# A change to a kernel

A Trainium2 kernel in Tile. Each change is traced through the code before it is run; then its result is given, and at the end why.

## The inputs

From the reference program:

~~~python
D_MODEL = 1024
BATCH = 1
SEQ = 2048
DEPTH = 1
DEC_BATCH = 8
DEC_SEQ = 8
PAST_LEN = 16384
PAGE_SIZE = 128
RET_HEADS = 4
RET_DK = 128
RET_DV = 128
RET_QK_W = RET_HEADS * RET_DK
RET_V_W = RET_HEADS * RET_DV
RET_CHUNK = 128
ROPE_BASE = 10000.0
SSM_W = D_MODEL // 2
SSM_GROUP = 16
SSM_GROUPS = SSM_W // SSM_GROUP
SSM_STATE = 64
DT_MIN = 1e-3
DT_MAX = 1e-1
D_FF = 4 * D_MODEL
N_BRANCH = 2
EPS = 1e-6
IN_SPLITS = (RET_QK_W, 2 * RET_QK_W, 2 * RET_QK_W + RET_V_W, 2 * RET_QK_W + 2 * RET_V_W,
             2 * RET_QK_W + 2 * RET_V_W + SSM_W, 2 * RET_QK_W + 2 * RET_V_W + SSM_W + D_MODEL)
IN_COLS = 2 * RET_QK_W + 2 * RET_V_W + SSM_W + N_BRANCH * D_MODEL
kernel_name = 'retnet_s5_gated_hybrid_step'
~~~

The reference program's inputs, by name, type and shape:

~~~text
x_prompt: float32 [1, 2048, 1024]
x_sample: float32 [8, 8, 1024]
c_prompt: float32 [1, 1024]
c_sample: float32 [8, 1024]
state_ret: float32 [1, 8, 4, 128, 128]
state_ssm_re: float32 [1, 8, 32, 64]
state_ssm_im: float32 [1, 8, 32, 64]
w_ada: float32 [1, 1024, 6144]
b_ada: float32 [1, 6144]
norm1_g: float32 [1, 1024]
norm2_g: float32 [1, 1024]
w_in: float32 [1, 1024, 4608]
ssm_lambda_re: float32 [1, 32, 64]
ssm_lambda_im: float32 [1, 32, 64]
ssm_log_dt: float32 [1, 32]
ssm_b_re: float32 [1, 32, 64, 16]
ssm_b_im: float32 [1, 32, 64, 16]
ssm_c_re: float32 [1, 32, 16, 64]
ssm_c_im: float32 [1, 32, 16, 64]
ssm_d: float32 [1, 32, 16]
w_glu: float32 [1, 512, 512]
w_br: float32 [1, 512, 1024]
w_bs: float32 [1, 512, 1024]
w_out: float32 [1, 1024, 1024]
w_up: float32 [1, 1024, 4096]
w_down: float32 [1, 4096, 1024]
norm_f_g: float32 [1024]
~~~

## The kernel

This version passes the check below. Parts that the changes do not touch are left out, as marked.

~~~python
import math
from contextlib import ExitStack
import numpy as np
import concourse.bass as bass
import concourse.tile as tile
from concourse import mybir
from concourse._compat import with_exitstack
F32 = mybir.dt.float32
F32R = mybir.dt.float32r
I32 = mybir.dt.int32
AF = mybir.ActivationFunctionType
ALU = mybir.AluOpType
AX = mybir.AxisListType
P = 128
D = 1024
SB = 512
NSB = 4
SS = 1
H = 4
G = 32
EPS = 1e-6
RING, RAW = 5, 2
ADA_W = 6 * D
SPLITS = dict(q=0, k=512, v=1024, g=1536, u=2048, gr0=2560, gr1=3072, gs0=3584, gs1=4096)
# ... lines 25 to 62 left out
def raw_ap(t, offset, ap):
    return bass.AP(tensor=t.tensor, offset=t.offset + offset, ap=ap)
class Layer:
    def __init__(self, tc, es, i, o):
        self.tc, self.nc, self.i, self.o = tc, tc.nc, i, o
        pool = lambda name, bufs, **k: es.enter_context(tc.tile_pool(name=name, bufs=bufs, **k))
        self.const = pool("const", 1)
        self.up = pool("units", 16)
        self.ring = pool("ring", RING)
        self.raw = pool("raw", RAW)
        self.w2 = pool("w2", 6)
        self.w4 = pool("w4", 2)
        self.sm = pool("sm", 12)
        self.dram = pool("dram", 1, space=bass.MemoryType.DRAM)
        self.pd = pool("pd", 4, space=bass.MemoryType.PSUM)
        self.pm = pool("pm", 4, space=bass.MemoryType.PSUM)
        self.fillers = []
    def unit(self, name, dt=F32, shape=(P, 4, 512)):
        return self.up.tile(list(shape), dt, tag="u", name=name)
    def work(self, name, shape, dt=F32):
        n = int(np.prod(shape[1:]))
        assert n <= 1024
        if n <= 512:
            return self.w2.tile(list(shape), dt, tag="w2", name=name)
        return self.w4.tile(list(shape), dt, tag="w4", name=name)
    def small(self, name, n, p=P):
        return self.sm.tile([p, n], F32, tag="s", name=name)
    def bank(self, name, shape):
        return self.pm.tile(list(shape), F32, tag="pm", name=name)
    def spawn(self, gen, wait=0):
        f = [gen, wait]
        self.fillers.append(f)
        if not wait:
            self.step(f)
        return f
    def step(self, f):
        try:
            f[1] = next(f[0]) or 1
        except StopIteration:
            self.fillers.remove(f)
    def tick(self):
        for f in list(self.fillers):
            f[1] -= 1
            if f[1] <= 0:
                self.step(f)
    def finish(self, *fs):
        while any(f in self.fillers for f in fs):
            self.tick()
    def views(self, name):
        i = self.i
        if name[:3] == "ada":
            w, c0, nk = i["w_ada"], 512 * int(name[3:]), 8
        elif name in SPLITS:
            w, c0, nk = i["w_in"], SPLITS[name], 8
        elif name == "glu":
            w, c0, nk = i["w_glu"], 0, 4
        elif name[:2] in ("br", "bs"):
            w, c0, nk = i["w_" + name[:2]], 512 * int(name[2]), 4
        elif name[:2] == "wo":
            w, c0, nk = i["w_out"], 512 * int(name[2]), 8
        elif name[:2] == "up":
            w, c0, nk = i["w_up"], 512 * int(name[2]), 8
        else:
            g, h = int(name[2]), "ab".index(name[3])
            w, c0, nk = i["w_down"][:, 512 * g:512 * g + 512, :], 512 * h, 4
        w = w[0].rearrange("(k p) n -> p k n", p=P)
        return [w[:, 2 * u:2 * u + 2, c0:c0 + 512] for u in range(nk // 2)]
    def plan(self, names):
        self.names = list(names)
        self.stream = [(n, v) for n in names for v in self.views(n)]
        self.fetched, self.split, self.used = 0, 0, 0
        self.rawq, self.wq = {}, {}
        self.at = 0
    def fetch(self):
        if self.fetched < len(self.stream):
            t = self.raw.tile([P, 2, 512], F32, name="wraw")
            self.nc.sync.dma_start(t, self.stream[self.fetched][1])
            self.rawq[self.fetched] = t
            self.fetched += 1
    def refill(self):
        nc = self.nc
        if self.split < len(self.stream):
            raw = self.rawq.pop(self.split)
            hi = self.ring.tile([P, 2, 512], F32R, name="whi")
            lo = self.ring.tile([P, 2, 512], F32R, name="wlo")
            nc.scalar.activation(hi, raw, AF.Copy)
            nc.gpsimd.tensor_sub(lo, raw, hi)
            self.wq[self.split] = (hi, lo)
            self.split += 1
        self.fetch()
    def weight(self, name):
        assert self.stream[self.used][0] == name, (self.stream[self.used][0], name)
        self.used += 1
        return self.wq.pop(self.used - 1)
    def block(self, name, kind, src, evac=None, sample=None, order="k"):
        nc = self.nc
        assert self.names[self.at] == name, (self.names[self.at], name)
        self.at += 1
        nu = sum(1 for n, _ in self.stream[self.used:self.used + 4] if n == name)
        nk = 2 * nu
        if order != "jd":
            banks = [self.pd.tile([P, 512], F32, tag="pd", name=f"pd_{name}") for _ in range(4)] if kind else []
            sb = self.bank(f"ps_{name}", [P, 512]) if sample else None
        def products(k, j, w, kk, cols):
            hi, lo = w
            if kind == "T":
                a = slice(j * P, j * P + P)
                xh, xl = src(k, j)
                xh, xl = xh[:, cols], xl[:, cols]
                mm = [(hi[:, kk, a], xh), (hi[:, kk, a], xl), (lo[:, kk, a], xh)]
            else:
                xh, xl = src(k, j)
                mm = [(xh, hi[:, kk]), (xh, lo[:, kk]), (xl, hi[:, kk])]
            for z, (a, b) in enumerate(mm):
                nc.tensor.matmul(banks[j][:, cols], a, b, start=(k == 0 and z == 0),
                                 stop=(k == nk - 1 and z == 2))
        def sample_products(k, w, kk):
            st = sample[0](k)
            m = st.shape[-1]
            for z in range(2):
                nc.tensor.matmul(sb[:m], st, w[z][:, kk], start=(k == 0 and z == 0),
                                 stop=(k == nk - 1 and z == 1))
        full = slice(0, 512)
        due = getattr(self, "due", False)
        if order == "k":
            for u in range(nu):
                w = self.weight(name)
                for j in range(4 if kind else 0):
                    for kk in range(2):
                        products(2 * u + kk, j, w, kk, full)
                    if u == nu - 1:
                        evac(j, banks[j])
                    if due and j == 0:
                        self.refill()
                        due = False
                    self.tick()
                if sample:
                    for kk in range(2):
                        sample_products(2 * u + kk, w, kk)
                    if u == nu - 1:
                        self.spawn(sample[1](sb))
                    if kind is None:
                        if due:
                            self.refill()
                        self.tick()
                due = True
            self.due = due
            return
        ws = [self.weight(name) for u in range(nu)]
        if due:
            self.refill()
        self.due = False
        if order == "jd":
            ws += [self.weight(name[:3] + "b") for _ in range(2)]
            self.at += 1
            for j in range(4):
                for d in range(2):
                    bk = self.pd.tile([P, 512], F32, tag="pd", name=f"pd_{name}")
                    for u in range(nu):
                        for kk in range(2):
                            xh, xl = src(2 * u + kk, j)
                            hi, lo = ws[2 * d + u]
                            for z, (a, w) in enumerate(((xh, hi[:, kk]), (xh, lo[:, kk]), (xl, hi[:, kk]))):
                                nc.tensor.matmul(bk, a, w, start=(u + kk + z == 0), stop=(2 * u + kk + z == 5))
                        if u == nu - 1:
                            evac(j, bk, d)
                        self.tick()
                        if j == 3 and not sample:
                            self.refill()
            if sample:
                for d in range(2):
                    sb = self.bank(f"ps_{name}", [P, 512])
                    for u in range(nu):
                        for kk in range(2):
                            for z in range(2):
                                nc.tensor.matmul(sb, sample[0](2 * u + kk), ws[2 * d + u][z][:, kk],
                                                 start=(u + kk + z == 0), stop=(u + kk + z == 3))
                        self.tick()
                        self.refill()
                    self.spawn(sample[1](sb, d))
            return
        if order == "j":
            for j in range(4):
                for u in range(nu):
                    for kk in range(2):
                        products(2 * u + kk, j, ws[u], kk, full)
                    if u == nu - 1:
                        evac(j, banks[j])
                    self.tick()
                    if j == 3 and not sample:
                        self.refill()
        else:
            for h in range(2):
                for u in range(nu):
                    for j in range(4):
                        for kk in range(2):
                            products(2 * u + kk, j, ws[u], kk, slice(256 * h, 256 * h + 256))
                        if h and u == nu - 1:
                            evac(j, banks[j])
                        if j % 2:
                            self.tick()
                    if h and not sample:
                        self.refill()
        if sample:
            for u in range(nu):
                for kk in range(2):
                    sample_products(2 * u + kk, ws[u], kk)
                self.tick()
                self.refill()
            self.spawn(sample[1](sb))
    def rsqrt(self, v, n, p=P):
        nc = self.nc
        y = self.small("y", n, p)
        t = self.small("t", n, p)
        nc.vector.tensor_scalar(y.bitcast(I32), v.bitcast(I32), -0.5, 1597463007.0, op0=ALU.mult, op1=ALU.add)
        for _ in range(3):
            nc.vector.tensor_mul(t, v, y)
            nc.vector.tensor_mul(t, t, y)
            nc.vector.tensor_scalar(t, t, -0.5, 1.5, op0=ALU.mult, op1=ALU.add)
            nc.vector.tensor_mul(y, y, t)
        return y
    def row_rstd(self, x, p=P):
        nc = self.nc
        ss = self.small("ss", 2, p)
        for h in range(2):
            junk = self.work("junk", [p, 512])
            nc.scalar.activation(junk, x[:, 512 * h:512 * h + 512], AF.Square, accum_out=ss[:, h:h + 1])
        yield 1
        v = self.small("v", 1, p)
        nc.vector.tensor_scalar(v, ss[:, 0:1], ss[:, 1:2], 1.0 / D, op0=ALU.add, op1=ALU.mult)
        nc.vector.tensor_scalar(v, v, EPS, None, op0=ALU.add)
        return self.rsqrt(v, 1, p)
    def now(self, gen):
        while True:
            try:
                next(gen)
            except StopIteration as e:
                return e.value
    def norm_t(self, x, s, b, hh, hl, j, xn=None):
        nc = self.nc
        r = yield from self.row_rstd(x)
        if xn is None:
            xn = self.work("xn", [P, D])
        nc.vector.tensor_scalar(xn, x, r, None, op0=ALU.mult)
        yield 2
        pts = []
        for q in range(2):
            pt = self.bank("pt", [P, 4, P])
            for a in range(4):
                k = 4 * q + a
                nc.tensor.transpose(pt[:, a], xn[:, k * P:k * P + P], self.ident)
            pts.append(pt)
        yield 1
        for q in range(2):
            self.norm_out(pts[q], q, s, b, hh, hl, j)
            yield 1
    def norm_out(self, pt, q, s, b, hh, hl, j):
        nc = self.nc
        m = self.work("m", [P, 4, P])
        for a in range(4):
            k = 4 * q + a
            nc.vector.tensor_scalar(m[:, a], pt[:, a], s[:, k:k + 1], b[:, k:k + 1], op0=ALU.mult, op1=ALU.add)
        c = slice(j * P, j * P + P)
        nc.scalar.activation(hh[q][:, :, c], m, AF.Copy)
        nc.gpsimd.tensor_sub(hl[q][:, :, c], m, hh[q][:, :, c])
    def norm_sample(self, x, s, b, st):
        nc = self.nc
        r = yield from self.row_rstd(x, 64)
        xn = self.work("xn", [64, D])
        nc.vector.tensor_scalar(xn, x, r, None, op0=ALU.mult)
        yield 2
        pt = self.bank("pt", [P, 8, 8, 8])
        for k in range(8):
            nc.tensor.transpose(pt[:, k], xn[:, k * P:k * P + P], self.ident[:64, :64])
        yield 1
        m = self.work("m", [P, 8, 8, 8])
        nc.vector.tensor_mul(m, pt, s[:, :, None, 1:9].to_broadcast([P, 8, 8, 8]))
        nc.vector.tensor_add(m, m, b[:, :, None, 1:9].to_broadcast([P, 8, 8, 8]))
        self.split_sample(st, m.rearrange("p k t b -> p k (t b)"))
    def split_sample(self, st, m):
        nc = self.nc
        nc.scalar.activation(st[:, :, 0:64], m, AF.Copy)
        nc.vector.tensor_sub(st[:, :, 64:P], m, st[:, :, 0:64])
    def sample_t(self, x, n, name):
        pt = self.bank(name, [P, n, 64])
        for k in range(n):
            self.nc.tensor.transpose(pt[:, k], x[:, k * P:k * P + P], self.ident[:64, :64])
        return pt
    def sample_sum(self, sb):
        t = self.work("st", [64, 512])
        self.nc.scalar.activation(t, sb[64:P], AF.Copy)
        self.nc.vector.tensor_add(t, t, sb[0:64])
        return t
    def setup(self):
        nc, i = self.nc, self.i
        cst = self.const
        V = nc.vector
        dma = nc.sync.dma_start
        self.c = c = cst.tile([P, C_N], F32, name="cpk")
        cc = self.work("cc", [9, D])
        dma(cc[0:1], i["c_prompt"])
        dma(cc[1:9], i["c_sample"])
        dma(c, i["cpk"])
        self.ident = c[:, C_ID:C_ID + P]
        self.mask = c[:, C_MASK:C_MASK + P]
        self.modd = self.dram.tile([9, ADA_W], F32, name="modd")
        self.usc = self.dram.tile([512, 512], F32, name="usc")
        self.usc2 = self.dram.tile([512, 64], F32, name="usc2")
        self.ysc = self.dram.tile([512, 512], F32, name="ysc")
        self.ysc2 = self.dram.tile([512, 64], F32, name="ysc2")
        self.s5c = self.dram.tile([8, P, 2048], F32, name="s5c")
        self.modT = cst.tile([P, 48, 9], F32, name="modT")
        self.s1 = cst.tile([P, 8, 9], F32, name="s1")
        self.s2 = cst.tile([P, 8, 9], F32, name="s2")
        self.gT = cst.tile([P, 2, 8], F32, name="gT")
        self.R = cst.tile([P, H, P], F32, name="R")
        self.cT = cst.tile([P, 8, 41], F32R, name="cT")
        s5 = self.s5_setup()
        next(s5)
        gn = self.work("gn", [16, P])
        dma(gn[0:8], i["norm1_g"].rearrange("o (k p) -> (o k) p", p=P))
        dma(gn[8:16], i["norm2_g"].rearrange("o (k p) -> (o k) p", p=P))
        wa = [self.unit("wa") for _ in range(8)]
        wv = i["w_ada"][0].rearrange("(k p) n -> p k n", p=P)
        def load(n):
            for a in range(2):
                dma(wa[2 * n + a], wv[:, 4 * a:4 * a + 4, 512 * n:512 * n + 512])
        load(0)
        ba = self.unit("ba", shape=(9, 2048))
        dma(ba, raw_ap(i["b_ada"], 0, [[0, 9], [1, 2048]]))
        load(1)
        xu = [self.unit("x0", shape=(P, 2, D)) for _ in range(2)]
        for j in range(2):
            self.x_rows(xu[0][:, j], 0, j)
        load(2)
        load(3)
        for j in range(2, 4):
            self.x_rows(xu[1][:, j - 2], 0, j)
        for _ in range(RAW):
            self.fetch()
        th = self.work("th", [9, D])
        nc.scalar.activation(th, cc, AF.Tanh, scale=0.5)
        V.scalar_tensor_tensor(th, th, 1.0, cc, op0=ALU.add, op1=ALU.mult)
        V.tensor_scalar(th, th, 0.5, None, op0=ALU.mult)
        pt = self.bank("pt", [P, 8, 9])
        for k in range(8):
            nc.tensor.transpose(pt[:, k], th[:, k * P:k * P + P], self.ident[:9, :9])
        pg = self.bank("pg", [P, 16])
        nc.tensor.transpose(pg, gn, self.ident[:16, :16])
        z = self.work("z", [P, 8, 41])
        V.memset(z, 0.0)
        V.tensor_copy(self.cT, z)
        V.tensor_copy(z[:, :, 0:9], pt)
        nc.scalar.activation(self.cT[:, :, 0:9], z[:, :, 0:9], AF.Copy)
        V.tensor_sub(self.cT[:, :, 32:41], z[:, :, 0:9], self.cT[:, :, 0:9])
        V.tensor_copy(self.gT.rearrange("p a k -> p (a k)"), pg)
        V.memset(self.R, 0.0)
        for _ in range(4):
            next(s5)
        self.hh = [self.unit("hh", F32R) for _ in range(2)]
        self.hl = [self.unit("hl", F32R) for _ in range(2)]
        s, bs = self.s1[:, :, 0], self.modT[:, 0:8, 0]
        pts = {}
        for n in range(4):
            pa = self.pd.tile([P, 512], F32, tag="pd", name=f"ps_ada{n}")
            for k in range(8):
                nc.tensor.matmul(pa[:9], z[:, k, 0:9], wa[2 * n + k // 4][:, k % 4], start=(k == 0), stop=(k == 7))
            if n in (1, 2):
                j = n - 1
                x = xu[0][:, j]
                r = self.now(self.row_rstd(x))
                V.tensor_scalar(x, x, r, None, op0=ALU.mult)
                for q in range(2):
                    pts[j, q] = self.bank("pt", [P, 4, P])
                    for a in range(4):
                        k = 4 * q + a
                        nc.tensor.transpose(pts[j, q][:, a], x[:, k * P:k * P + P], self.ident)
            self.mod_out(n, pa[0:9], ba[:, 512 * n:512 * n + 512])
            if n == 3:
                self.scales(n)
            elif n == 0:
                next(s5)
            else:
                next(s5)
        for j in range(2):
            for q in range(2):
                self.norm_out(pts[j, q], q, s, bs, self.hh, self.hl, j)
        for _ in range(RING):
            self.refill()
        for j in range(2, 4):
            self.spawn(self.norm_t(xu[1][:, j - 2], s, bs, self.hh, self.hl, j, xu[1][:, j - 2]))
        self.late_setup = s5
    def mod_out(self, n, p, bias):
        nc = self.nc
        t = self.work("mt", [9, 512])
        nc.vector.tensor_add(t, p, bias)
        if n in (4, 5, 10, 11):
            nc.sync.dma_start(self.modd[:, 512 * n:512 * n + 512], t)
        pt = self.pd.tile([P, 4, 9], F32, tag="pd", name="ptm")
        for a in range(4):
            nc.tensor.transpose(pt[:, a], t[:, a * P:a * P + P], self.ident[:9, :9])
        nc.vector.tensor_copy(self.modT[:, 4 * n:4 * n + 4], pt)
    def scales(self, n):
        V = self.nc.vector
        s, o, g = (self.s1, 8, 0) if n == 3 else (self.s2, 32, 1)
        V.tensor_scalar(s, self.modT[:, o:o + 8], 1.0, None, op0=ALU.add)
        V.tensor_mul(s, s, self.gT[:, g, :, None].to_broadcast([P, 8, 9]))
    def ada(self, n):
        nc, i = self.nc, self.i
        def evac(sb):
            t = self.work("mt", [9, 512])
            bi = self.work("bi", [9, 512])
            nc.sync.dma_start(bi, raw_ap(i["b_ada"], 512 * n, [[0, 9], [1, 512]]))
            nc.scalar.activation(t, sb[32:41], AF.Copy)
            yield 2
            nc.vector.tensor_add(t, t, bi)
            nc.vector.tensor_add(t, t, sb[0:9])
            if n in (4, 5, 10, 11):
                nc.sync.dma_start(self.modd[:, 512 * n:512 * n + 512], t)
            yield 1
            pt = self.bank("pt", [P, 4, 9])
            for a in range(4):
                nc.tensor.transpose(pt[:, a], t[:, a * P:a * P + P], self.ident[:9, :9])
            yield 1
            nc.vector.tensor_copy(self.modT[:, 4 * n:4 * n + 4], pt)
            if n == 9:
                self.scales(n)
        self.block(f"ada{n}", None, None, sample=(lambda k: self.cT[:, k], evac))
    def mod_row(self, t, n, p=P):
        if p == P:
            src = raw_ap(self.modd, n * D, [[0, P], [1, D]])
        else:
            src = raw_ap(self.modd, ADA_W + n * D, [[0, 8], [ADA_W, 8], [1, D]])
        self.nc.sync.dma_start(t, src)
    def s5_setup(self):
        nc, i = self.nc, self.i
        cst = self.const
        V = nc.vector
        self.cs5 = cs5 = cst.tile([P, 5, G], F32, name="cs5")
        self.carry = cst.tile([P, G], F32, name="carry")
        self.g0 = cst.tile([P, G], F32, name="g0")
        W = self.unit("s5w", shape=(P, 32, 64))
        cnt = [0]
        def new():
            cnt[0] += 1
            return W[:, cnt[0] - 1]
        lam = self.work("lam", [G, 4, 64])
        for a, nm in ((0, "ssm_lambda_re"), (2, "ssm_lambda_im")):
            nc.sync.dma_start(lam[:, a], i[nm][0])
            nc.sync.dma_start(lam[:, a + 1], i[nm][0])
        ldt = new()[:, 0:G]
        nc.sync.dma_start(ldt, raw_ap(i["ssm_log_dt"], 0, [[0, P], [1, G]]))
        bc = self.unit("s5bc", shape=(P, 4, G, 16))
        Bb, Bs, Cn, Cs = (bc[:, a] for a in range(4))
        for a, (x0, x1) in ((0, ("ssm_b_re", "ssm_b_im")), (1, ("ssm_b_im", "ssm_b_re"))):
            nc.sync.dma_start(bc[0:64, a], i[x0][0].rearrange("g p m -> p g m"))
            nc.sync.dma_start(bc[64:P, a], i[x1][0].rearrange("g p m -> p g m"))
        cc = self.unit("s5cc", shape=(P, 4, 2, 2, 64))
        for a, (x0, x1) in ((0, ("ssm_c_re", "ssm_c_im")), (1, ("ssm_c_im", "ssm_c_re"))):
            for h, nm in ((0, x0), (1, x1)):
                nc.sync.dma_start(cc[:, :, a, h], i[nm][0].rearrange("(f g) m p -> (g m) f p", f=4))
        dcol = cst.tile([P, G], F32, name="dcol")
        for a in range(8):
            nc.sync.dma_start(dcol[16 * a:16 * a + 16], i["ssm_d"][0].rearrange("g m -> m g"))
        yield
        V.memset(self.carry, 0.0)
        V.memset(self.g0, 0.0)
        pl = self.bank("pl", [P, 2, G])
        for a in range(2):
            nc.tensor.transpose(pl[:, a], lam[:, 2 * a:2 * a + 2].rearrange("g a p -> g (a p)"), self.ident[:G, :G])
        l2 = new()
        V.tensor_copy(l2, pl.rearrange("p a g -> p (a g)"))
        lr, li = l2[:, 0:G], l2[:, G:64]
        for a, dst in ((0, Cn), (1, Cs)):
            pc = self.bank("pc", [P, 4, P])
            for f in range(4):
                nc.tensor.transpose(pc[:, f], cc[:, f, a].rearrange("q h p -> q (h p)"), self.ident)
            nc.scalar.activation(dst.rearrange("p g m -> p (g m)"), pc.rearrange("p f q -> p (f q)"), AF.Copy)
        nc.gpsimd.tensor_scalar(Cn[64:P], Cn[64:P], -1.0, None, op0=ALU.mult)
        yield
        LOG2E, L1, L2 = 1.4426950408889634, 0.693145751953125, 1.4286068203094173e-06
        def expm1(x, n):
# ... lines 545 to 561 left out
        dt, _ = expm1(ldt, G)
# ... lines 563 to 569 left out
        yield
        qf, r, z, s, v, s2 = (new() for _ in range(6))
        qi = new().bitcast(I32)
        V.tensor_scalar(qf, th2, 1.0 / (2 * math.pi), None, op0=ALU.mult)
# ... lines 574 to 581 left out
        V.tensor_scalar(r, r, 0.125, None, op0=ALU.mult)
        V.tensor_mul(z, r, r)
        V.tensor_scalar(s, z, -1.0 / math.factorial(11), None, op0=ALU.mult)
        for d in (9, 7, 5, 3):
            sg = 1.0 if d in (5, 9) else -1.0
            V.scalar_tensor_tensor(s, s, sg / math.factorial(d), z, op0=ALU.add, op1=ALU.mult)
        V.scalar_tensor_tensor(s, s, 1.0, r, op0=ALU.add, op1=ALU.mult)
        V.tensor_scalar(v, z, -1.0 / math.factorial(12), None, op0=ALU.mult)
        for d in (10, 8, 6, 4, 2):
            sg = 1.0 if d in (2, 6, 10) else -1.0
            V.scalar_tensor_tensor(v, v, sg / math.factorial(d), z, op0=ALU.add, op1=ALU.mult)
        yield
        for _ in range(3):
            V.tensor_scalar(z, v, -1.0, 1.0, op0=ALU.mult, op1=ALU.add)
            V.tensor_mul(s2, s, s)
            V.tensor_scalar(v, s2, 2.0, None, op0=ALU.mult)
            V.scalar_tensor_tensor(s, s, 2.0, z, op0=ALU.mult, op1=ALU.mult)
        co = new()
# ... lines 600 to 603 left out
        t, x, d, f = new(), new(), new(), new()
        lo = slice(0, G)
        V.tensor_mul(x[:, lo], em[:, lo], co[:, lo])
        V.tensor_sub(x[:, lo], x[:, lo], v[:, lo])
# ... lines 608 to 733 left out
    def s5(self, b, pace=6):
        nc = self.nc
        V = nc.vector
        smp = b == SS
        W = 72 if smp else 64
# ... lines 739 to 741 left out
        if smp:
# ... lines 743 to 746 left out
            XS = hs[:, 256:512].rearrange("p (g b) -> p g b", b=8)
# ... lines 748 to 757 left out
        def step(st, UT):
# ... lines 759 to 764 left out
            C, S = (pk[:, 1536 + 256 * a:1792 + 256 * a].rearrange("p (g c) -> p g c", g=4) for a in range(2))
# ... lines 766 to 773 left out
            Y = UT[:, 4 * st4:4 * st4 + 4]
            X = px[:, :, 0:64]
# ... lines 776 to 805 left out
        UT = []
        for half in range(2):
# ... lines 808 to 860 left out
    def retention(self, b, q, k, v, g, rh, rl):
        nc = self.nc
        V = nc.vector
        c = self.c
        sp = lambda t, n: t[:, n * P:n * P + P]
        def chunk(n):
            R = self.R
# ... lines 868 to 914 left out
    def head_rstd(self, sq, od, od2, p):
        V = self.nc.vector
        ms = self.small("ms", H, p)
        V.tensor_reduce(ms, sq[:p], axis=AX.X, op=ALU.add)
        V.tensor_mul(ms, ms, od2)
        V.tensor_scalar(ms, ms, EPS, None, op0=ALU.add)
        f = self.rsqrt(ms, H, p)
        V.tensor_mul(f, f, od)
        return f
    def retention_sample(self, z, st):
        nc = self.nc
        V = nc.vector
# ... lines 927 to 948 left out
        qn, kn, vn, gn = (V3(z[:, a]) for a in range(4))
        V.tensor_mul(vn, vn, c[:, C_SVD:C_SVD + H, None].to_broadcast([64, H, P]))
        yield 2
        ps = self.bank("pss", [64, H, 64])
        for h in range(H):
            nc.tensor.matmul(ps[:, h], kT[:, h], qT[:, h], start=True, stop=True)
        yield 1
        V.tensor_mul(ib, ps, c[:, None, C_SMASK:C_SMASK + 64].to_broadcast([64, H, 64]))
        pi = self.bank("pis", [P, H, 8, 8])
        rts = {}
        def load(b):
            rts[b] = self.work("rt", [P, 2, H, P])
            nc.sync.dma_start(rts[b][:, 0], self.i["state_ret"][0, b].rearrange("h d e -> d h e"))
        load(0)
        for b in range(8):
            R0, R1 = rts[b][:, 0], rts[b][:, 1]
            km = self.work("km", [64, H, P])
            nc.gpsimd.tensor_scalar(km, kn, c[:, C_BM + b:C_BM + b + 1], None, op0=ALU.mult)
            if b < 7:
                load(b + 1)
            yield 3
            pv = self.bank("pkv", [P, H, P])
            for h in range(H):
                nc.tensor.matmul(pi[:, h, b], R0[:, h], qT[:, h].rearrange("p (t b) -> p t b", b=8)[:, :, b],
# ... lines 973 to 975 left out
            V.tensor_add(R1, pv, R0)
            nc.gpsimd.tensor_mul(R1, R1, self.c[:, C_G8:C_G8 + H, None].to_broadcast([P, H, P]))
            nc.sync.dma_start(self.o[5][0, b].rearrange("h d e -> d h e"), R1)
        V.tensor_copy(iT.rearrange("p h (t b) -> p h b t", b=8), pi)
        yield 1
        po = self.bank("pos", [64, H, P])
        for h in range(H):
            nc.tensor.matmul(po[:, h], ib[:, h], vn[:, h], start=True, stop=False)
            nc.tensor.matmul(po[:, h], iT[:, h], self.ident, start=False, stop=True)
        yield 1
        nc.scalar.activation(t, po, AF.Square)
        f = self.head_rstd(t, c[:, C_SOD:C_SOD + H], c[:, C_SOD2:C_SOD2 + H], 64)
        V.tensor_mul(o, po, f[:, :, None].to_broadcast([64, H, P]))
        V.tensor_mul(o, o, gn)
        yield 3
        pt = self.sample_t(qk[:64, 1024:1536], H, "prs")
        yield 1
        self.split_sample(st, pt)
    def x_rows(self, t, b, j):
        src = raw_ap(self.i["x_prompt"], (b * SB + P * j) * D, [[D, 8], [8 * D, 16], [1, D]])
        return self.nc.sync.dma_start(t, src)
    def xs_rows(self, t):
        self.nc.sync.dma_start(t, raw_ap(self.i["x_sample"], 0, [[D, 8], [8 * D, 8], [1, D]]))
    def ln1(self, b):
        self.hh = [self.unit("hh", F32R) for _ in range(2)]
        self.hl = [self.unit("hl", F32R) for _ in range(2)]
        xu = [self.unit("xu", shape=(P, 2, D)) for _ in range(2)]
        for j in range(4):
            self.x_rows(xu[j // 2][:, j % 2], b, j)
        if b == SS:
            self.hS = self.unit("hS", F32R, shape=(P, 8, P))
            xs = self.unit("xs", shape=(64, D))
            self.xs_rows(xs)
        yield 4
        fs = []
        for j in range(4):
            fs.append(self.spawn(self.norm_t(xu[j // 2][:, j % 2], self.s1[:, :, 0], self.modT[:, 0:8, 0],
                                             self.hh, self.hl, j, xu[j // 2][:, j % 2])))
            yield 6
        if b == SS:
            fs.append(self.spawn(self.norm_sample(xs, self.s1, self.modT[:, 0:8], self.hS)))
        while any(f in self.fillers for f in fs):
            yield 1
    def run(self):
        names = []
        late = iter(range(4, 12))
        for b in range(NSB):
            for n in ("u", "q", "k", "v", "g", "gr0", "gs0", "gr1", "gs1"):
                names.append(n)
                if b == 0 and n != "gs1":
                    names.append(f"ada{next(late)}")
            names += ["glu", "br0", "br1", "bs0", "bs1", "wo0", "wo1"]
            for g in range(9):
                if g < 8:
                    names.append(f"up{g}")
                if g > 0:
                    names += [f"dn{g - 1}a", f"dn{g - 1}b"]
        self.plan(names)
        self.setup()
        late = iter(range(4, 12))
        for b in range(NSB):
            self.super_block(b, late)
        self.finish(*self.fillers)
    def super_block(self, b, late):
        nc = self.nc
        V = nc.vector
        c = self.c
        smp = b == SS
        hh, hl = self.hh, self.hl
        srcT = lambda h, l: (lambda k, j: (h[k // 4][:, k % 4], l[k // 4][:, k % 4]))
        srcN = lambda h, l: (lambda k, j: (h[k // 4][:, k % 4, j * P:j * P + P], l[k // 4][:, k % 4, j * P:j * P + P]))
        def more_ada():
            if b == 0:
                n = next(late, None)
                if n is not None:
                    self.ada(n)
        S = lambda st, ev: (lambda k: st[:, k], ev) if smp else None
        hS = zS = None
        if smp:
            hS = self.hS
            zS = self.unit("zS", shape=(64, 4, 512))
            gaS = self.dram.tile([64, 4, 512], F32, name="gaS")
        def ev_u(j, p):
            t = self.work("ue", [P, 512])
            nc.scalar.activation(t.rearrange("p (s n c) -> p n s c", s=8, n=4),
                                 p.rearrange("p (n s c) -> p n s c", s=8, n=4), AF.Copy)
            nc.sync.dma_start(self.usc[j * P:j * P + P], t)
        def ev_us(sb):
            t = self.sample_sum(sb)
            yield 2
            pt = self.sample_t(t, 4, "pus")
            yield 1
            t2 = self.work("ust", [P, 4, 64])
            V.tensor_copy(t2, pt)
            nc.sync.dma_start(self.usc2.rearrange("(f p) n -> p f n", p=P), t2)
        rot = self.unit("rot", shape=(P, 2, 512))
        nc.sync.dma_start(rot, self.i["rot"][b])
        if b == 0:
            s5 = self.spawn(self.late_setup, 2)
        self.block("u", "T", srcT(hh, hl), ev_u, S(hS, ev_us), order="h" if b == 0 else "k")
        if b:
            s5 = self.spawn(self.s5(b), 8)
        more_ada()
        qU, kU = self.unit("qU"), self.unit("kU")
        def ev_rot(dst):
            def f(j, p):
                t = self.work("rt2", [P, 512])
                V.tensor_mul(dst[:, j], p, rot[:, 0])
                V.tensor_mul(t[0:64], p[64:P], rot[64:P, 1])
                V.tensor_mul(t[64:P], p[0:64], rot[0:64, 1])
                nc.gpsimd.tensor_add(dst[:, j], dst[:, j], t)
            return f
        def ev_z(a):
            def f(sb):
                t = self.sample_sum(sb)
                if a < 3:
                    V.tensor_copy(zS[:, a], t)
                else:
                    nc.scalar.activation(zS[:, a], t, AF.Tanh, scale=0.5)
                    V.scalar_tensor_tensor(zS[:, a], zS[:, a], 1.0, t, op0=ALU.add, op1=ALU.mult)
                return
                yield
            return f
        self.block("q", "T", srcT(hh, hl), ev_rot(qU), S(hS, ev_z(0)))
        more_ada()
        self.block("k", "T", srcT(hh, hl), ev_rot(kU), S(hS, ev_z(1)))
        more_ada()
        if b == 0:
            self.finish(s5)
            s5 = self.spawn(self.s5(b, 4))
        vU, gU = self.unit("vU"), self.unit("gU")
        def ev_v(j, p):
            V.tensor_mul(vU[:, j].rearrange("p (h e) -> p h e", h=H), p.rearrange("p (h e) -> p h e", h=H),
                         c[:, C_VD:C_VD + H, None].to_broadcast([P, H, P]))
        def ev_g(j, p):
            nc.scalar.activation(gU[:, j], p, AF.Tanh, scale=0.5)
            V.scalar_tensor_tensor(gU[:, j], gU[:, j], 1.0, p, op0=ALU.add, op1=ALU.mult)
        self.block("v", "N", srcN(hh, hl), ev_v, S(hS, ev_z(2)))
        more_ada()
        self.block("g", "N", srcN(hh, hl), ev_g, S(hS, ev_z(3)))
        more_ada()
        self.finish(s5)
        rh, rl = self.unit("rh", F32R), self.unit("rl", F32R)
        fr = []
        if smp:
            sB = self.unit("sB", F32R, shape=(P, 3, 4, P))
            retS = sB[:, 0]
            fr.append(self.spawn(self.retention_sample(zS, retS), 2))
        fr.append(self.spawn(self.retention(b, qU, kU, vU, gU, rh, rl), 40 if smp else 2))
        gate = {}
        def ev_gate(n):
            def f(j, p):
                nc.scalar.activation(gate[n][:, j], p, AF.Tanh, scale=0.5)
            return f
        def ev_gS(a):
            def f(sb):
                t = self.sample_sum(sb)
                nc.scalar.activation(t, t, AF.Tanh, scale=0.5)
                nc.sync.dma_start(gaS[:, a], t)
                return
                yield
            return f
        for a, n in enumerate(("gr0", "gs0", "gr1", "gs1")):
            gate[n] = self.unit(n)
            self.block(n, "T", srcT(hh, hl), ev_gate(n), S(hS, ev_gS(a)))
            more_ada()
        self.finish(*fr)
# ... lines 1143 to 1145 left out
        for f in range(4):
            t = self.work("yl", [P, 512])
            nc.sync.dma_start(t, self.ysc[f * P:f * P + P])
            nc.scalar.activation(gw[:, f].rearrange("p (n s c) -> p n s c", s=8, n=4),
# ... lines 1150 to 1153 left out
        if smp:
            geS, smS = sB[:, 1], sB[:, 2]
            gws = self.work("gws", [P, 4, 64])
            nc.sync.dma_start(gws, self.ysc2.rearrange("(f p) n -> p f n", p=P))
            self.split_sample(geS, gws)
        sh, sl = self.unit("sh", F32R), self.unit("sl", F32R)
        def ev_glu(j, p):
            t = self.work("tg", [P, 512])
            nc.scalar.activation(t, p, AF.Tanh, scale=0.25)
            V.scalar_tensor_tensor(t, t, 1.0, gw[:, j], op0=ALU.add, op1=ALU.mult)
            nc.scalar.activation(sh[:, j], t, AF.Copy)
            nc.gpsimd.tensor_sub(sl[:, j], t, sh[:, j])
        def ev_gluS(sb):
            t = self.sample_sum(sb)
            nc.scalar.activation(t, t, AF.Tanh, scale=0.25)
            yield 2
            pt = self.sample_t(t, 4, "pgs")
            yield 1
            V.scalar_tensor_tensor(gws, pt, 1.0, gws, op0=ALU.add, op1=ALU.mult)
            self.split_sample(smS, gws)
        one = lambda h, l: (lambda k, j: (h[:, k], l[:, k]))
        self.block("glu", "T", one(gh, gl), ev_glu, S(geS, ev_gluS))
        def ev_br(d):
            def f(j, p):
                V.scalar_tensor_tensor(gate[f"gr{d}"][:, j], gate[f"gr{d}"][:, j], 1.0, p, op0=ALU.add, op1=ALU.mult)
            return f
# ... lines 1180 to 1204 left out
        def ev_bs(d):
            def f(j, p):
                t = self.work("tb", [P, 512])
                V.scalar_tensor_tensor(t, gate[f"gs{d}"][:, j], 1.0, p, op0=ALU.add, op1=ALU.mult)
                V.tensor_add(t, t, gate[f"gr{d}"][:, j])
                nc.scalar.activation(mh[d][:, j], t, AF.Copy)
                nc.gpsimd.tensor_sub(ml[d][:, j], t, mh[d][:, j])
            return f
# ... lines 1213 to 1222 left out
        def ev_wo(d):
            def f(j, p):
                t = self.work("tw", [P, 512])
                e = slice(512 * d, 512 * d + 512)
                x = x1[j // 2][:, j % 2]
                V.scalar_tensor_tensor(t, p, 0.125, gt1[:, e], op0=ALU.mult, op1=ALU.mult)
                V.tensor_add(x[:, e], x[:, e], t)
                if d:
                    self.spawn(self.norm_t(x, self.s2[:, :, 0], self.modT[:, 24:32, 0], h2h, h2l, j))
            return f
# ... lines 1233 to 1240 left out
        def ev_woS(d):
            def f(sb):
                t = self.sample_sum(sb)
                e = slice(512 * d, 512 * d + 512)
                V.scalar_tensor_tensor(t, t, 0.125, g1S[:, e], op0=ALU.mult, op1=ALU.mult)
                V.tensor_add(x1S[:, e], x1S[:, e], t)
                if d:
                    yield from self.norm_sample(x1S, self.s2, self.modT[:, 24:32], h2S)
            return f
# ... lines 1250 to 1253 left out
        def ev_up(g):
            def f(j, p):
                t, t2 = self.work("tu", [P, 512]), self.work("tv", [P, 512])
                nc.scalar.activation(t, p, AF.Relu)
                V.tensor_mul(t2, t, p)
                nc.scalar.activation(act[g][0][:, j], t2, AF.Copy)
                nc.gpsimd.tensor_sub(act[g][1][:, j], t2, act[g][0][:, j])
            return f
        def ev_upS(g):
            def f(sb):
                t = self.sample_sum(sb)
                V.scalar_tensor_tensor(t, t, 0.0, t, op0=ALU.max, op1=ALU.mult)
                yield 2
                pt = self.sample_t(t, 4, "pas")
                yield 1
                self.split_sample(actS[g], pt)
            return f
        def ev_dn(g, d=None):
            def f(j, p, d=d):
                a = acc[j // 2][:, j % 2, 512 * d:512 * d + 512]
                if g == 0:
                    nc.scalar.activation(a, p, AF.Copy)
                else:
                    V.tensor_add(a, a, p)
                if g == 7 and d == 1:
                    self.spawn(self.output(b, j, acc[j // 2][:, j % 2], x1[j // 2][:, j % 2], gt2))
            return f
        def ev_dnS(g, d=None):
            def f(sb, d=d):
                t = self.sample_sum(sb)
                a = accS[:, 512 * d:512 * d + 512]
                if g == 0:
                    V.tensor_copy(a, t)
                else:
                    V.tensor_add(a, a, t)
                if g == 7 and d == 1:
                    yield from self.output_sample(accS, x1S)
                return
                yield
# ... lines 1293 to 1322 left out
    def output(self, b, j, acc, x1, gt2):
        nc = self.nc
        nc.vector.tensor_mul(acc, acc, gt2[:, 0])
        yield 1
        nc.gpsimd.tensor_add(acc, acc, x1)
        yield 2
        r = yield from self.row_rstd(acc)
        yield 1
        nc.vector.scalar_tensor_tensor(acc, acc, r, gt2[:, 1], op0=ALU.mult, op1=ALU.mult)
        nc.sync.dma_start(raw_ap(self.o[0], (b * SB + P * j) * D, [[D, 8], [8 * D, 16], [1, D]]), acc)
# ... lines 1333 to 1347 left out
def tile_layer(ctx, tc, ins, outs):
    k = Layer(tc, ctx, ins, outs)
    k.run()
_INS = ['x_prompt', 'x_sample', 'c_prompt', 'c_sample', 'state_ret', 'state_ssm_re', 'state_ssm_im', 'w_ada', 'b_ada',
        'norm1_g', 'norm2_g', 'w_in', 'ssm_lambda_re', 'ssm_lambda_im', 'ssm_log_dt', 'ssm_b_re', 'ssm_b_im',
        'ssm_c_re', 'ssm_c_im', 'ssm_d', 'w_glu', 'w_br', 'w_bs', 'w_out', 'w_up', 'w_down', 'norm_f_g']
_OUTS = [((1, 2048, 1024), 'float32'), ((8, 8, 1024), 'float32'), ((1, 1, 4, 128, 128), 'float32'),
         ((1, 1, 32, 64), 'float32'), ((1, 1, 32, 64), 'float32'), ((1, 8, 4, 128, 128), 'float32'),
         ((1, 8, 32, 64), 'float32'), ((1, 8, 32, 64), 'float32')]
def _build(arrays_by_name):
    import concourse.bacc as _bacc
    nc = _bacc.Bacc("TRN2", target_bir_lowering=False, num_devices=1)
    arrays, ins, outs = {}, {}, []
    for name, a in arrays_by_name.items():
        arrays[f"in_{name}_dram"] = a
        ins[name] = nc.dram_tensor(f"in_{name}_dram", a.shape, mybir.dt.from_np(a.dtype), kind="ExternalInput").ap()
    for i, (shape, dtype) in enumerate(_OUTS):
        outs.append(nc.dram_tensor(f"out_{i}_dram", shape, mybir.dt.from_np(np.dtype(dtype)), kind="ExternalOutput").ap())
    with tile.TileContext(nc) as tc:
        tile_layer(tc, ins, outs)
    return nc, arrays
def kernel(**inputs):
    from concourse.bass_utils import run_bass_kernel_spmd as _run
    a = {name: np.ascontiguousarray(inputs[name]) for name in _INS}
    a["cpk"], a["rot"] = _constants()
    nc, arrays = _build(a)
    r = _run(nc, [arrays], core_ids=[0])
    return tuple(r.results[0][f"out_{i}_dram"] for i in range(len(_OUTS)))
~~~

## The check

Each version is built for the chip and then run in the instruction-level simulator with its race detector on. The run must end, and the outputs must be finite and agree with the reference within bounds. A version can fail by a data race, a semaphore race, a deadlock, NaN or inf, wrong values, a read of memory that it has not written, or a refusal by the build. The simulator fills memory that was never written with NaN and refuses most reads of bytes that still belong to an earlier tile. Tile gives a tile its slot at its first write; tiles of one tag take their slots in the order in which the code first writes them, while other ready work may be reordered; a deadlock over slots is found when the kernel is built.

## Change 1, to the kernel above

~~~diff
--- before.py
+++ after.py
@@ -154,7 +154,7 @@
         assert self.stream[self.used][0] == name, (self.stream[self.used][0], name)
         self.used += 1
         return self.wq.pop(self.used - 1)
-    def block(self, name, kind, src, evac=None, sample=None, order="k"):
+    def block(self, name, kind, src, evac=None, sample=None, order="k", mid=None):
         nc = self.nc
         assert self.names[self.at] == name, (self.names[self.at], name)
         self.at += 1
@@ -206,6 +206,8 @@
                             self.refill()
                         self.tick()
                 due = True
+                if mid and u == nu // 2 - 1:
+                    mid()
             self.due = due
             return
         ws = [self.weight(name) for u in range(nu)]
@@ -377,8 +379,6 @@
         self.gT = cst.tile([P, 2, 8], F32, name="gT")
         self.R = cst.tile([P, H, P], F32, name="R")
         self.cT = cst.tile([P, 8, 41], F32R, name="cT")
-        s5 = self.s5_setup()
-        next(s5)
         gn = self.work("gn", [16, P])
         dma(gn[0:8], i["norm1_g"].rearrange("o (k p) -> (o k) p", p=P))
         dma(gn[8:16], i["norm2_g"].rearrange("o (k p) -> (o k) p", p=P))
@@ -387,19 +387,19 @@
         def load(n):
             for a in range(2):
                 dma(wa[2 * n + a], wv[:, 4 * a:4 * a + 4, 512 * n:512 * n + 512])
+        xu = [self.unit("x0", shape=(P, 2, D)) for _ in range(2)]
+        ba = self.unit("ba", shape=(9, 2048))
         load(0)
-        ba = self.unit("ba", shape=(9, 2048))
+        self.x_rows(xu[0][:, 0], 0, 0)
         dma(ba, raw_ap(i["b_ada"], 0, [[0, 9], [1, 2048]]))
-        load(1)
-        xu = [self.unit("x0", shape=(P, 2, D)) for _ in range(2)]
-        for j in range(2):
-            self.x_rows(xu[0][:, j], 0, j)
+        self.x_rows(xu[0][:, 1], 0, 1)
         load(2)
-        load(3)
         for j in range(2, 4):
             self.x_rows(xu[1][:, j - 2], 0, j)
-        for _ in range(RAW):
-            self.fetch()
+        self.fetch()
+        load(1)
+        self.fetch()
+        load(3)
         th = self.work("th", [9, D])
         nc.scalar.activation(th, cc, AF.Tanh, scale=0.5)
         V.scalar_tensor_tensor(th, th, 1.0, cc, op0=ALU.add, op1=ALU.mult)
@@ -409,7 +409,7 @@
             nc.tensor.transpose(pt[:, k], th[:, k * P:k * P + P], self.ident[:9, :9])
         pg = self.bank("pg", [P, 16])
         nc.tensor.transpose(pg, gn, self.ident[:16, :16])
-        z = self.work("z", [P, 8, 41])
+        z = self.unit("z", shape=(P, 8, 41))
         V.memset(z, 0.0)
         V.tensor_copy(self.cT, z)
         V.tensor_copy(z[:, :, 0:9], pt)
@@ -417,41 +417,42 @@
         V.tensor_sub(self.cT[:, :, 32:41], z[:, :, 0:9], self.cT[:, :, 0:9])
         V.tensor_copy(self.gT.rearrange("p a k -> p (a k)"), pg)
         V.memset(self.R, 0.0)
-        for _ in range(4):
-            next(s5)
         self.hh = [self.unit("hh", F32R) for _ in range(2)]
         self.hl = [self.unit("hl", F32R) for _ in range(2)]
-        s, bs = self.s1[:, :, 0], self.modT[:, 0:8, 0]
-        pts = {}
-        for n in range(4):
+        x = [xu[j // 2][:, j % 2] for j in range(4)]
+        def ada(n):
             pa = self.pd.tile([P, 512], F32, tag="pd", name=f"ps_ada{n}")
             for k in range(8):
                 nc.tensor.matmul(pa[:9], z[:, k, 0:9], wa[2 * n + k // 4][:, k % 4], start=(k == 0), stop=(k == 7))
-            if n in (1, 2):
-                j = n - 1
-                x = xu[0][:, j]
-                r = self.now(self.row_rstd(x))
-                V.tensor_scalar(x, x, r, None, op0=ALU.mult)
-                for q in range(2):
-                    pts[j, q] = self.bank("pt", [P, 4, P])
-                    for a in range(4):
-                        k = 4 * q + a
-                        nc.tensor.transpose(pts[j, q][:, a], x[:, k * P:k * P + P], self.ident)
             self.mod_out(n, pa[0:9], ba[:, 512 * n:512 * n + 512])
-            if n == 3:
-                self.scales(n)
-            elif n == 0:
-                next(s5)
-            else:
-                next(s5)
-        for j in range(2):
-            for q in range(2):
-                self.norm_out(pts[j, q], q, s, bs, self.hh, self.hl, j)
+        def turn(q, j):
+            pt = self.bank("pt", [P, 4, P])
+            for a in range(4):
+                k = 4 * q + a
+                nc.tensor.transpose(pt[:, a], x[j][:, k * P:k * P + P], self.ident)
+            return pt
+        def half(q):
+            ada(q)
+            if q == 0:
+                for j in range(2):
+                    r = self.now(self.row_rstd(x[j]))
+                    V.tensor_scalar(x[j], x[j], r, None, op0=ALU.mult)
+            pts = [turn(q, j) for j in range(2)]
+            ada(2 + q)
+            self.scales(2 + q)
+            for j in range(4):
+                if q == 0 and j > 1:
+                    r = self.now(self.row_rstd(x[j]))
+                    V.tensor_scalar(x[j], x[j], r, None, op0=ALU.mult)
+                if j > 1:
+                    pts.append(turn(q, j))
+                self.norm_out(pts[j], q, self.s1[:, :, 0], self.modT[:, 0:8, 0], self.hh, self.hl, j)
+        half(0)
+        self.late_setup = self.s5_setup()
+        next(self.late_setup)
         for _ in range(RING):
             self.refill()
-        for j in range(2, 4):
-            self.spawn(self.norm_t(xu[1][:, j - 2], s, bs, self.hh, self.hl, j, xu[1][:, j - 2]))
-        self.late_setup = s5
+        return lambda: half(1)
     def mod_out(self, n, p, bias):
         nc = self.nc
         t = self.work("mt", [9, 512])
@@ -464,9 +465,10 @@
         nc.vector.tensor_copy(self.modT[:, 4 * n:4 * n + 4], pt)
     def scales(self, n):
         V = self.nc.vector
-        s, o, g = (self.s1, 8, 0) if n == 3 else (self.s2, 32, 1)
-        V.tensor_scalar(s, self.modT[:, o:o + 8], 1.0, None, op0=ALU.add)
-        V.tensor_mul(s, s, self.gT[:, g, :, None].to_broadcast([P, 8, 9]))
+        s, g = (self.s1, 0) if n < 4 else (self.s2, 1)
+        k = slice(4 * (n % 2), 4 * (n % 2) + 4)
+        V.tensor_scalar(s[:, k], self.modT[:, 4 * n:4 * n + 4], 1.0, None, op0=ALU.add)
+        V.tensor_mul(s[:, k], s[:, k], self.gT[:, g, k, None].to_broadcast([P, 4, 9]))
     def ada(self, n):
         nc, i = self.nc, self.i
         def evac(sb):
@@ -485,7 +487,7 @@
                 nc.tensor.transpose(pt[:, a], t[:, a * P:a * P + P], self.ident[:9, :9])
             yield 1
             nc.vector.tensor_copy(self.modT[:, 4 * n:4 * n + 4], pt)
-            if n == 9:
+            if n in (8, 9):
                 self.scales(n)
         self.block(f"ada{n}", None, None, sample=(lambda k: self.cT[:, k], evac))
     def mod_row(self, t, n, p=P):
@@ -522,8 +524,8 @@
             for h, nm in ((0, x0), (1, x1)):
                 nc.sync.dma_start(cc[:, :, a, h], i[nm][0].rearrange("(f g) m p -> (g m) f p", f=4))
         dcol = cst.tile([P, G], F32, name="dcol")
-        for a in range(8):
-            nc.sync.dma_start(dcol[16 * a:16 * a + 16], i["ssm_d"][0].rearrange("g m -> m g"))
+        V.memset(dcol, 0.0)
+        nc.sync.dma_start(dcol[112:P], i["ssm_d"][0].rearrange("g m -> m g"))
         yield
         V.memset(self.carry, 0.0)
         V.memset(self.g0, 0.0)
@@ -1031,7 +1033,7 @@
                 if g > 0:
                     names += [f"dn{g - 1}a", f"dn{g - 1}b"]
         self.plan(names)
-        self.setup()
+        self.mid = self.setup()
         late = iter(range(4, 12))
         for b in range(NSB):
             self.super_block(b, late)
@@ -1072,7 +1074,7 @@
         nc.sync.dma_start(rot, self.i["rot"][b])
         if b == 0:
             s5 = self.spawn(self.late_setup, 2)
-        self.block("u", "T", srcT(hh, hl), ev_u, S(hS, ev_us), order="h" if b == 0 else "k")
+        self.block("u", "T", srcT(hh, hl), ev_u, S(hS, ev_us), mid=None if b else self.mid)
         if b:
             s5 = self.spawn(self.s5(b), 8)
         more_ada()
~~~

### Trace

**Step 1. The diff, in order.**
- `block` gains `mid`. In order "k" it is called after unit `nu // 2 - 1`.
- `setup`: `s5_setup` and its first `next` leave the start. `xu` and `ba` are created earlier, and the loads run 0, x0 row block 0, `ba`, x0 row block 1, 2, x2 and x3, fetch, 1, fetch, 3.
- `z` moves from tag "w4" to tag "u", shape (P, 8, 41).
- The four-trip `ada` loop becomes `half(0)` and `half(1)`. `half(0)` runs in `setup`; `half(1)` is returned as a closure. The tags touched are "pd" (`pa`, `ptm`), "pm" (`pt`), "u" (`hh`, `hl`) and "s" and "w2" through `row_rstd` and `norm_out`.
- `scales(n)` now works on four columns, for n = 2, 3, 8, 9.
- `dcol`: eight DMAs become a memset and one DMA into partitions 112 to 127.
- `run` keeps the closure in `self.mid`. Block "u" of b = 0 goes from order "h" to order "k" with that `mid`.

**Step 2. Loads and `half(0)` inputs.** `ada(0)` reads `wa[0]`, `wa[1]` (load 0), and `ada(2)` reads `wa[4]`, `wa[5]` (load 2). `ba` columns 0..511 and 1024..1535 come from its single DMA. `ada(1)` and `ada(3)` read wa 2, 3 and 6, 7, from loads 1 and 3. Every `wa` tile has a writer earlier in the code than its reader, and Tile orders DMA before matmul by data.

**Step 3. `scales` by columns.** n = 2 gives `k = slice(0, 4)` and reads `modT[:, 8:12]`, written by `mod_out(2)`. n = 3 gives `slice(4, 8)` and `modT[:, 12:16]`. n = 8 reads 32:36 and n = 9 reads 36:40, which together are the old `o = 32` range of eight. The broadcast shape [P, 4, 9] matches `s[:, k]`. `norm_out(…, 0, …)` uses columns 0..3 of `s1` and of `modT[:, 0:8]`, and `mod_out(0)` and `scales(2)` have written exactly those. Columns 4..7 are needed only with q = 1. This closes.

**Step 4. PSUM in `half(0)`.** Are there enough "pd" slots? `pa0`, `ptm`, `pa2`, `ptm` are first written in that order, and each is read out by a Vector add or copy with no later dependence. Tag "pm" carries `pt`, `pg`, then four `turn` tiles, each freed by `norm_out`. At most two or three are live at once against four. No cycle here.

**Step 5. SBUF units up to `mid`.** Tag "u" has 16 slots. First writes are wa0, wa1, x0[0], ba, wa4, wa5, x0[1], wa2, wa3, wa6, wa7, z (12), then hh[0], hl[0] (14). The first `s5_setup` segment adds s5w, s5bc, s5cc (17), and `rot` makes 18. `ada(0)` and `ada(2)` have released four `wa` slots by then, so on the printed lines alone hh[1] and hl[1] are numbers 19 and 20, which 16 + 4 covers. Segments of `s5_setup` run on ticks 2 to 8 before `mid`, and whether they create further units lies in omitted lines; that is not decided here.

**Step 6. `z` as a unit.** 8 · 41 · 4 = 1312 bytes fit in an 8192-byte slot. `z` is memset, then columns 0..8 are copied in, and `z[:, k, 0:9]` is read by the adas. `ada(1)` and `ada(3)` keep it alive until `half(1)`, as counted in step 5.

**Step 7. Weight ring in order "k".** `setup` refills five times, giving stream units 0..4. Block "u" has `nu = 4` and `nk = 8`. u = 0 takes unit 0 with `due` False. u = 1 takes unit 1 and refills unit 5 at j = 0, into the slot unit 0 left. `rawq` always holds the next unit, because each refill ends with a `fetch`. No starvation before `mid`.

**Step 8. What is held when `mid` runs.** `mid and u == nu // 2 - 1` is true at u = 1. What PSUM does the block own then? The line is
`banks = [self.pd.tile([P, 512], F32, tag="pd", …) for _ in range(4)] if kind else []`
with `kind = "T"`, so four tiles. At u = 0, j = 0, 1, 2, 3, `products(0, j, …)` issues matmuls with `start=(k == 0 and z == 0)`, the first write of each. All four take slots at u = 0. The pool is `pool("pd", 4, …)`, so no slot remains. At u = 1 the matmuls cover k = 2, 3. `evac(j, banks[j])` runs only for `u == nu - 1`, that is u = 3, and the stop flag comes at k = 7. Hence at `mid` all four "pd" slots are held, and each is still to be accumulated into at k = 4..7.

**Step 9. What `half(1)` needs.** Its first call is `ada(1)`:
`pa = self.pd.tile([P, 512], F32, tag="pd", …)`
followed by a matmul into `pa[:9]`. This is a fifth live tile of tag "pd". `mod_out` would then create `ptm`, also "pd". Could an earlier tile supply the slot? `pa` and `ptm` of `half(0)` have been released, but those slots are the ones the block banks occupy. The pool has four in all, and "pm" is a separate pool that cannot lend.

**Step 10. Can the banks be freed without `half(1)`?** Their release follows `ev_u(j, banks[j])`, which reads after the k = 7 matmul. For k = 4..7, `srcT` gives `h[k // 4]`, meaning `hh[1]` and `hl[1]`. Their only writers for b = 0 are `norm_out(pts[j], 1, …)` in `half(1)`, which uses `s1` columns 4..7 and `modT` columns 4..7. Those come from `mod_out(1)`, `mod_out(3)` and `scales(3)`, which read `pa`. The cycle is: `pa` of `ada(1)` waits for a "pd" slot, the slot waits for `ev_u`, `ev_u` waits for the k = 4..7 matmuls, and these wait for `hh[1]`, which waits for `pa`. Reordering ready work does not break it, since each link is a data dependence or a slot. First writes also follow code order within the tag, so `pa` cannot move ahead of the block's banks.

**Step 11. Was this avoided before?** Previously all four adas ran in `setup`, before any bank of block "u" was written, and the late `ada(n)` blocks use `self.bank` ("pm") with `kind = None`. The "pd" allocation during a block is new with `mid`.

**Step 12. `dcol`.** Partitions 0..111 now hold 0 where they held `ssm_d`. All bytes are written, memset before DMA. Whether the values matter depends on users of `dcol` in omitted lines; it would show only at run time, after the build.

**Step 13. Weighing.** The `dcol` and unit-count questions stay open but concern omitted lines. The "pd" cycle rests wholly on printed lines, holds on every schedule and is met when slots are assigned in the build. The forecast is that the build stops on a slot deadlock at the first matmul of `ada(1)`.

Verdict before the run: it deadlocks (chance of passing: 3 in 100).

### Result

The version deadlocked.

~~~text
DeadlockException: Deadlock detected!
Tile ps_ada1_619 (needed by I-620, InstMatmult from kernel.py::426) is waiting for a slot of tag 'pd' of pool 'pd' (bufs=4); all of that tag's slots are held by pd_u_394, pd_u_395, pd_u_396, pd_u_397.
Tile whi_810 (needed by I-812, InstActivation from kernel.py::148) is waiting for a slot of tag 'whi' (without tag= or offset=, a tile's tag is its name) of pool 'ring' (bufs=5); all of that tag's slots are held by whi_374, whi_380, whi_386, whi_495, whi_709.
Tile wraw_814 (needed by I-815, InstDMACopy from kernel.py::139) is waiting for a slot of tag 'wraw' (without tag= or offset=, a tile's tag is its name) of pool 'raw' (bufs=2); all of that tag's slots are held by wraw_499, wraw_713.
If the tiles on a line above must be live at the same time, raise bufs= for their tag or give some of them another tag.
  line 1375, in kernel: nc, arrays = _build(a)
  line 1368, in _build: with tile.TileContext(nc) as tc:
~~~

## Trying a fix

Steps 8 to 10 found this fault. The first line's `ps_ada1_619` is the fifth live "pd" tile behind `pd_u_394` to `pd_u_397`. The `whi_810` and `wraw_814` lines follow from it, since their pools drain only as block "u" advances. Both `pa` and `ptm` need slots outside "pd".

~~~diff
--- before.py
+++ after.py
@@ -422,5 +422,5 @@
         x = [xu[j // 2][:, j % 2] for j in range(4)]
         def ada(n):
-            pa = self.pd.tile([P, 512], F32, tag="pd", name=f"ps_ada{n}")
+            pa = self.bank(f"ps_ada{n}", [P, 512])
             for k in range(8):
                 nc.tensor.matmul(pa[:9], z[:, k, 0:9], wa[2 * n + k // 4][:, k % 4], start=(k == 0), stop=(k == 7))
@@ -460,5 +460,5 @@
         if n in (4, 5, 10, 11):
             nc.sync.dma_start(self.modd[:, 512 * n:512 * n + 512], t)
-        pt = self.pd.tile([P, 4, 9], F32, tag="pd", name="ptm")
+        pt = self.bank("ptm", [P, 4, 9])
         for a in range(4):
             nc.tensor.transpose(pt[:, a], t[:, a * P:a * P + P], self.ident[:9, :9])
~~~

With `pa` and `ptm` in "pm", `half(1)` asks for no "pd" slot, so `hh[1]` and `hl[1]` can be written and the four banks of block "u" drain. The new peak in "pm" is two `turn` tiles plus `pa` and `ptm` of `ada(3)`, four against four. A bank that an omitted segment of `s5_setup` holds across a yield could tighten this, and the narrowed `dcol` is still untested. Both are weighed as smaller risks. Chance of passing: 77 in 100.

The patched version passed the check.

The run confirms that block "u" drains and that the narrowed `dcol` and the "u" count pass; the patched version was not run on a chip. The patch cures the fault; its lines can add a wait for a "pm" slot, and they put `pa` and `ptm` into the code order of first writes within "pm". It gives up spare "pm" room, also in `half(0)`, where "pd" was free. "four against four" overcounts: `tensor_add(t, p, bias)` reads `pa` before `ptm` is written, so three are live. The bank across a yield was a guess at omitted lines.

## Why change 1 failed

The rule comes from the code and the message: a tag with bufs=4 cannot supply a fifth tile when the release of all four depends on that tile's result. In the passing kernel these same "pd" lines ran in `setup`, before block "u" wrote a bank, so each slot came free without any result of a later tile of the tag. Both moves are needed, since a "pd" `ptm` would wait on the same four banks.

On a chip. The build stops while the instructions are being ordered, so no program exists and nothing reaches a chip.

The trace in hindsight. The forecast of the trace was right, by the real cause, and steps 8 to 10 decided it. Step 11 is false in one phrase: 'The "pd" allocation during a block is new with `mid`'. Order "jd" already allocates `bk = self.pd.tile(...)` inside a block; what is new is one requested while four open banks depend on it. Step 7 claimed no starvation only before `mid`, and the recount agrees: the waiting `whi` tile is unit 7, with units 2 to 6 held. Steps 5 and 12 left unit counts and `dcol` open on omitted lines. The patched version keeps both, so the check accepts them. Step 1 misnames the old tag of `z`: `work` gives 8 · 41 = 328 elements the tag "w2", not "w4"; the forecast does not rest on it.

To carry over. When work is moved into the middle of an accumulation that holds every slot of a PSUM tag, check whether the moved work takes a tile of that tag and whether the rest of the accumulation reads what it produces.
